# A change to a kernel

A Trainium2 kernel in raw Bass. Each change is traced through the code before it is run; then its result is given, and at the end why.

## The inputs

From the reference program:

~~~python
D_MODEL = 1024
BATCH = 1
SEQ = 512
DEPTH = 2
GRID_W = 64
D_MIX = D_MODEL
ATTN_WIDTH = D_MIX // 2
SSD_WIDTH = D_MIX - ATTN_WIDTH
HEAD_DIM = 64
N_Q_HEADS = ATTN_WIDTH // HEAD_DIM
N_KV_HEADS = 2
KV_WIDTH = N_KV_HEADS * HEAD_DIM
Q_BLOCK = 128
ROPE_THETA = 10000.0
ROPE_AXIS_DIM = HEAD_DIM // 2
SSD_HEAD_DIM = 64
SSD_HEADS = SSD_WIDTH // SSD_HEAD_DIM
SSD_GROUPS = 2
D_STATE = 128
D_CONV = 5
CONV_PAD = D_CONV // 2
CHUNK = 128
CONV_CH = SSD_WIDTH + 2 * SSD_GROUPS * D_STATE
DT_MIN = 0.001
DT_MAX = 0.1
D_IN_PROJ = ATTN_WIDTH + 2 * KV_WIDTH + SSD_WIDTH + CONV_CH + 2 * SSD_HEADS
D_FF = -(-8 * D_MODEL // (3 * 256)) * 256
EPS = 1e-6
SWA_Q_HEADS = 8
SWA_KV_HEADS = 2
WINDOW = 128
BLOCK = 128
DIFF_HEADS = 4
DIFF_QK_DIM = 64
DIFF_V_DIM = 2 * DIFF_QK_DIM
D_FF_2 = ((8 * D_MODEL // 3 + 127) // 128) * 128
CONV_WIDTH = 3
NEG = -1e30
SWA_Q = SWA_Q_HEADS * HEAD_DIM
SWA_KV = SWA_KV_HEADS * HEAD_DIM
DIFF_Q = DIFF_HEADS * 2 * DIFF_QK_DIM
def setup_inputs(seed=0):
    out = dict(first_inputs(seed))
    for name, value in second_inputs(seed + 1).items():
        if name != "x":
            out[name + "_2"] = value
    return out
def setup_inputs(seed=0):
    import zlib
    import numpy as np
    out = dict(_drawn_inputs(seed))
    spreads = {}
    factors = {'q_norm_w': 8.0,
     'k_norm_w': 8.0,
     'norm_ffn_w': 2.749,
     'g_attn_2': 2.987,
     'qn_a_2': 8.0,
     'kn_a_2': 8.0,
     'sink_2': 8.0,
     'qn_b_2': 7.747,
     'kn_b_2': 8.0,
     'lk2_2': 4.905,
     'subln_2': 3.865,
     'g_ffn_2': 3.123,
     'conv_b_2': 4.474}
    for name, (base, spread) in spreads.items():
        noise = np.random.default_rng([zlib.crc32(name.encode()), seed]).standard_normal(out[name].shape)
        drawn = base * np.exp(spread * noise) if base else spread * noise
        out[name] = __import__('jax').numpy.asarray(drawn.astype(out[name].dtype))
    for name, factor in factors.items():
        out[name] = (out[name] * factor).astype(out[name].dtype)
    return out
~~~

## The kernel

This version passes the check below. Parts that the changes do not touch are left out, as marked.

~~~python
from contextlib import ExitStack
import numpy as np
import concourse.bass as bass
from concourse import mybir
F32 = mybir.dt.float32
F32R = mybir.dt.float32r
BF16 = mybir.dt.bfloat16
ALU = mybir.AluOpType
ACT = mybir.ActivationFunctionType
AX = mybir.AxisListType
P = 128
D_MODEL, SEQ, LAYERS = 1024, 512, 2
KT = D_MODEL // P
TB = SEQ // P
HD = 64
D_FF = 2816
FT = D_FF // P
CHUNKS = (4, 6, 6, 6)
COLS = 256
GW = KT * COLS
QUARTERS = D_MODEL // COLS
IN_A, IN_B = 10, 9
KVD = 2 * P + 16
BLOCK = (KT // 2) * P
HALF = SEQ // 2
FIRST, ADDED, SEVEN, DOWN_WIDTH = [0], [0], [], {}
for _lay in range(2 * LAYERS):
    _g = FIRST[-1] + (IN_A if _lay < LAYERS else IN_B) + QUARTERS
    for _n, _size in enumerate(CHUNKS):
        if _n >= 1:
            SEVEN += range(_g, _g + _size) if _lay < LAYERS else range(_g + 1, _g + _size, 2)
        _g += _size
        for _q in range(QUARTERS):
            DOWN_WIDTH[_g + _q] = _size * COLS
        _g += QUARTERS
# ... lines 36 to 41 stand in the diff
NEG = -1e30
HEADS, SSD_STATE = 8, 128
RS = HEADS * HD
A_MIX, A_FFN = 0, 8
A_CW, A_CB = 16, 56
# ... lines 47 to 49 left out
A_FIN = 236
# ... lines 51 to 56 left out
B_CW, B_CB = 539, 539 + 3 * FT
NB = B_CB + FT
# ... lines 59 to 63 left out
def build(nc, weights, params_a, params_b, consts, x_in, x_out):
    with ExitStack() as ctx:
        def sb(name, shape, dt=F32):
            return ctx.enter_context(nc.sbuf_tensor(name, shape, dt))
        def sem(name):
            return ctx.enter_context(nc.semaphore(name))
        def overlay(stack, name, *plans):
# ... lines 71 to 78 left out
            stack.enter_context(nc.sbuf_tensor(name, [P, -(-most // 4)], F32))
# ... lines 80 to 85 left out
        par_b = sb("par_b", [P, LAYERS, NB])
# ... lines 87 to 111 left out
        w_all = [sb(f"w_all{s}", [P, 7 * BLOCK]) for s in range(2)]
# ... lines 113 to 155 left out
        with ExitStack() as stage:
# ... lines 157 to 160 left out
            gate, silu, up = ([stage.enter_context(nc.sbuf_tensor(f"{kind}{j}", [P, width], F32)) for j in range(2)]
# ... lines 162 to 187 left out
        w_in = [sem(f"w_in{s}") for s in range(2)]
# ... lines 189 to 222 left out
        gate_ready, silu_done, prod_done, act_hi_done, act_ready = (
            sem(n) for n in ("gate_ready", "silu_done", "prod_done", "act_hi_done", "act_ready"))
# ... lines 225 to 239 left out
        out_done = sem("out_done")
        t_sum_ready, seven_hi, seven_ready = (sem(n) for n in ("t_sum_ready", "seven_hi", "seven_ready"))
        w_sums_a, w_sums_b, a_hi_done, a_ready = (sem(n) for n in ("w_sums_a", "w_sums_b", "a_hi_done", "a_ready"))
        p1_done, p6_done, p7_done, p4_done = (sem(n) for n in ("p1_done", "p6_done", "p7_done", "p4_done"))
# ... lines 244 to 249 stand in the diff
        def done_with(g, half):
            return 2 * g + half + 1
        def uses(j, g):
            return (g + 1 - j // 2) // 2
        def ffn_first(lay):
            return FIRST[lay] + (IN_A if lay < LAYERS else IN_B) + QUARTERS
        def last_down(g):
            lay = max(n for n in range(2 * LAYERS) if FIRST[n] <= g)
            return g - (FIRST[lay + 1] - QUARTERS)
# ... lines 259 to 261 left out
            return 2 * ((g + t // 2) % 2) + t % 2
        def x_at(lay, tile):
            return ADDED[lay] + tile + 1
        def last_tile(lay, k):
# ... lines 266 to 273 stand in the diff
            return g % 2 if g < FIRST[LAYERS] else 0
        def z_bank(g):
            return 5 + g % 2
        def z_uses(g):
            return sum(1 for q in SEVEN if q < g and q % 2 == g % 2)
        def mix_weight(lay, k):
# ... lines 280 to 283 left out
            return par_b[:, lay - LAYERS, B_MIX + k:B_MIX + k + 1]
        def ffn_weight(lay, k):
            if lay < LAYERS:
                return par_a[:, lay, A_FFN + k:A_FFN + k + 1]
            return par_b[:, lay - LAYERS, B_FFN + k:B_FFN + k + 1]
        block = ctx.enter_context(nc.Block())
        @block.sync
        def _(sp):
# ... lines 292 to 299 left out
            sp.dma_start(par_b[:, :, :], params_b).then_inc(aux_in, 16)
            for g in range(2, TOTAL):
                sp.wait_ge(w_ready, g - 1)
                cols = slice(0, width_of(g))
                sp.dma_start(w_raw[g % 2][:, cols], weights[g][:, cols]).then_inc(w_in[g % 2], 16)
# ... lines 305 to 309 left out
        def _(act):
            def split_hi(g):
                s = g % 2
                act.wait_ge(w_in[s], 16 * (g // 2))
# ... lines 314 to 316 left out
            def split_half(g, part):
                s = g % 2
                act.wait_ge(w_in[s], 16 * (g // 2))
# ... lines 320 to 324 left out
            def split_quarter(lay, g, part):
                s = g % 2
                act.wait_ge(w_in[s], 16 * (g // 2))
# ... lines 328 to 334 left out
            def norm_hi(hi, k, weight):
                nc.scalar.activation(hi[:, k, :], residual[:, k, :], ACT.Identity, scale=weight).then_inc(h_hi_done, 1)
# ... lines 337 to 341 left out
            def final_square(k):
# ... lines 343 to 345 left out
                nc.scalar.activation(out[:, :], residual[:, k, :], ACT.Square,
                                     scale=par_a[:, 0, A_FIN + k:A_FIN + k + 1]).then_inc(sq2_done, 1)
# ... lines 348 to 375 left out
            def evict_tokens(g, parts, squares):
                for half in range(2):
                    act.wait_ge(bank_done, done_with(g, half))
                    src = bank[2 * (g % 2) + half]
                    for t in (2 * half, 2 * half + 1):
                        for c0, width, dst in parts:
                            at = (t % 2) * COLS + c0
                            nc.scalar.activation(dst(t), src[:, at:at + width], ACT.Copy, scale=rstd[:, t:t + 1])
                        at = (t % 2) * COLS
                        last = nc.scalar.activation(squares[:, t, 512:640], src[:, at:at + 128], ACT.Square, scale=rstd[:, t:t + 1])
# ... lines 386 to 388 left out
            def tile_hi(count, base, dst, scale=None):
                act.wait_ge(t_done, base + count + 1)
                kw = {} if scale is None else {"scale": scale}
                nc.scalar.activation(dst, bank[turn_bank(base, count)][:, :], ACT.Identity, **kw).then_inc(t_hi_done, 1)
            def pair_exp(lay, i, par_, width, probs):
# ... lines 394 to 397 left out
                nc.scalar.activation(probs[i % 2][par_][:, 0:width], bank[S_BANKS[i % 2][par_]][:, 0:width], ACT.Exp,
                                     bias=neg_max[:, c:c + 1], accum_out=denom[:, c:c + 1]).then_inc(e_done, 1)
# ... lines 400 to 406 left out
                nc.scalar.activation(r_sb[:, :], bank[3][:, :], ACT.Copy).then_inc(r_taken, 1)
            def out_hi(lay, t, on, hi):
                act.wait_ge(o_free, 4 * lay + t + 1)
# ... lines 410 to 415 stand in the diff
                    act.activation(silu[j][:, :], src, ACT.Silu).then_inc(silu_done, 1)
                    if j == 0:
                        split_hi(g + 2)
                if first is not None:
                    first()
                for j in range(2):
                    act.wait_ge(prod_done, f + j + 1)
                    act.activation(act_hi[:, 2 * i + j, :], up[j][:, :], ACT.Identity).then_inc(act_hi_done, 1)
                split_hi(g + 3)
            def seven_a(g):
                s = g % 2
                act.wait_ge(w_sums_a, ORDER[g] + 1)
                act.wait_ge(bank_done, 2 * (g - 2) + (1 if g - 2 in ORDER else 2))
                nc.scalar.activation(w_hi[s][:, :], w_all[s][:, 0:4 * BLOCK], ACT.Copy).then_inc(a_hi_done, 1)
            def seven_b(g):
                s = g % 2
                act.wait_ge(w_sums_b, ORDER[g] + 1)
                act.wait_ge(bank_done, 2 * (g - 2) + 2)
                nc.scalar.activation(extra(g)[0][:, :], w_all[s][:, 4 * BLOCK:7 * BLOCK], ACT.Copy).then_inc(w_hi_done, 1)
            def prepare(g, whole):
                if g in ORDER:
                    seven_a(g)
                    if whole:
                        seven_b(g)
                else:
                    split_hi(g)
            def whole_inputs_hi(k):
                nc.scalar.activation(h_ffn_hi[:, k, :], h_norm[:, k, :], ACT.Copy).then_inc(seven_hi, 1)
            def input_sums_hi(lay, n):
                act.wait_ge(t_sum_ready, 4 * lay + n + 1)
                m = (0, 2, 1, 3)[n]
                nc.scalar.activation(t_hi[:, m, :, :], t_raw[:, m, :, :], ACT.Copy).then_inc(seven_hi, 1)
            def inputs_hi(m):
                k0, at = ((0, 0), (KT // 2, 0), (KT // 2, HALF))[m]
                nc.scalar.activation(d_hi[:, m, :, :], h_norm[:, k0:k0 + KT // 2, at:at + HALF], ACT.Copy).then_inc(seven_hi, 1)
            def feed_forward_seven(lay):
                g, f = ffn_first(lay), lay * FT
                def all_sums():
                    for n in range(4):
                        input_sums_hi(lay, n)
                plain_pair(lay, False, g, f, 0)
                plain_pair(lay, False, g + 2, f + 2, 1, all_sums)
# ... lines 458 to 462 left out
                for dq in range(QUARTERS):
                    prepare(g + 2, dq < QUARTERS - 1)
                    g += 1
                for chunk, n in list(enumerate(CHUNKS))[1:]:
                    for idx in range(n):
                        q, part = ORDER[g], 3 * (ORDER[g] // 2)
# ... lines 469 to 472 left out
                        if idx % 2 == 1:
                            act.wait_ge(gate_part, q)
                            act.activation(silu[1][:, :], gate[1][:, 1:SEQ + 1], ACT.Silu).then_inc(silu_part, 1)
                        elif idx > 0:
                            act.wait_ge(prod_done, f + 1)
                            act.activation(act_hi[:, idx - 1, :], up[1][:, :], ACT.Identity).then_inc(act_hi_done, 1)
# ... lines 479 to 482 left out
                        if idx % 2 == 1:
                            act.wait_ge(gate_part, q + 1)
                            act.activation(silu[0][:, HALF:SEQ], gate[0][:, 1 + HALF:1 + SEQ], ACT.Silu).then_inc(silu_part, 1)
                        elif idx > 0:
                            act.wait_ge(prod_done, f + 2)
                            act.activation(act_hi[:, idx - 2, :], up[0][:, :], ACT.Identity).then_inc(act_hi_done, 1)
                            f += 2
                        if idx % 2 == 0:
                            act.wait_ge(bank_done, done_with(g, 0))
                            act.activation(silu[0][:, 0:HALF], bank[2 * (g % 2)][:, 0:HALF], ACT.Silu).then_inc(bank_free[2 * (g % 2)], 1)
# ... lines 493 to 495 left out
                    for j in (1, 0):
                        act.wait_ge(prod_done, f + 2 - j)
                        act.activation(act_hi[:, n - 2 + j, :], up[j][:, :], ACT.Identity).then_inc(act_hi_done, 1)
                    f += 2
                    for dq in range(QUARTERS):
                        if chunk + 1 < len(CHUNKS):
                            prepare(g + 2, dq < QUARTERS - 1)
                        else:
                            after_down(lay, g, 2 * dq)
# ... lines 505 to 512 stand in the diff
                    c = tile + j
                    nc.scalar.activation(silu[j][:, :], bank[2 * (g % 2) + j][:, :], ACT.Identity,
# ... lines 515 to 524 stand in the diff
                for dq in range(QUARTERS):
# ... lines 526 to 531 stand in the diff
                    for i in range(n // 2):
                        tile = f - lay * FT
                        middle_tap(g, 0, tile)
                        conv_silu_of(0, f)
                        middle_tap(g, 1, tile)
                        act.wait_ge(p1_done, ORDER[g + 1] + 1)
# ... lines 538 to 542 left out
                        for j in (1, 0):
                            act.wait_ge(prod_done, f + 2 - j)
                            act.activation(act_hi[:, 2 * i + j, :], up[j][:, :], ACT.Identity).then_inc(act_hi_done, 1)
# ... lines 546 to 551 left out
                    for dq in range(QUARTERS):
                        if chunk + 1 < len(CHUNKS):
                            prepare(g + 2, True)
                        elif lay + 1 < 2 * LAYERS:
                            after_down(lay, g, 2 * dq)
# ... lines 557 to 559 left out
            def evict_pair(g, half, dst, func=ACT.Copy, squares=None, free_at=None):
                act.wait_ge(bank_done, done_with(g + 1, half))
                for t in (2 * half, 2 * half + 1):
                    j = pair_bank(g, t)
                    last = nc.scalar.activation(dst(t), bank[j][:, :], func, scale=rstd[:, t:t + 1])
                    if squares is not None:
                        if free_at is not None:
                            act.wait_ge(rope_ready, free_at + 5)
                        last = nc.scalar.activation(squares[:, t, 0:512], bank[j][:, :], ACT.Square, scale=rstd[:, t:t + 1])
# ... lines 569 to 586 left out
            for lay in range(LAYERS):
                g0 = FIRST[lay]
                par = par_a[:, lay, :]
                def evict_kv(half):
                    g = g0 + 2
                    act.wait_ge(bank_done, done_with(g + 1, half))
                    for t in (2 * half, 2 * half + 1):
# ... lines 594 to 596 left out
                        nc.scalar.activation(A["a_squares"][:, t, 512:640], bank[j][:, 0:P], ACT.Square,
                                             scale=rstd[:, t:t + 1]).then_inc(bank_free[j], 1)
# ... lines 599 to 613 left out
                def conv_middle(m):
# ... lines 615 to 620 left out
                    nc.scalar.activation(acc[:, :], pad[:, 2:SEQ + 2], ACT.Identity,
                                         bias=par[:, A_CB + m:A_CB + m + 1],
                                         scale=par[:, A_CW + 16 + m:A_CW + 17 + m]).then_inc(conv_mid, 1)
# ... lines 624 to 765 left out
            for l in range(LAYERS):
# ... lines 767 to 791 left out
                def diff_exp(i, c):
# ... lines 793 to 796 left out
                    nc.scalar.activation(probs[i % 2][c][:, :], bank[DS_BANKS[i % 2][c]][:, :], ACT.Exp,
                                         bias=neg_max[:, n:n + 1], accum_out=denom[:, n:n + 1]).then_inc(de_done, 1)
# ... lines 799 to 846 left out
        def _(dve):
            def split_lo(g):
# ... lines 849 to 851 left out
                nc.vector.tensor_tensor(w_lo[s][:, cols], w_raw[s][:, cols], w_hi[s][:, cols].bitcast(F32),
                                        ALU.subtract).then_inc(w_ready, 1)
            def norm_lo(n, hi, lo, k, weight):
                dve.wait_ge(h_hi_done, 8 * n + k + 1)
                nc.vector.scalar_tensor_tensor(lo[:, k, :], residual[:, k, :], weight,
                                               hi[:, k, :].bitcast(F32), ALU.mult, ALU.subtract).then_inc(h_ready, 1)
            def norm_stats(n):
                dve.wait_ge(stat_done, n + 1)
                if n == 2 * LAYERS:
# ... lines 861 to 863 left out
                    nc.vector.scalar_tensor_tensor(var[:, :], rstd_fin[:, :], EPS, var[:, :], ALU.mult, ALU.add).then_inc(var_ready, 1)
                else:
                    nc.vector.tensor_scalar(var[:, :], bank[4][:, 0:TB], 1.0 / D_MODEL, EPS, ALU.mult, ALU.add).then_inc(var_ready, 1)
            def add_tile(lay, g, half, tile):
                j = 2 * (g % 2) + half
                dve.wait_ge(bank_done, done_with(g, half))
                nc.vector.tensor_tensor(residual[:, tile, :], bank[j][:, :], residual[:, tile, :], ALU.add).then_inc(bank_free[j], 1)
# ... lines 871 to 910 left out
            def rope_stat(squares_at, t, H, col, squares):
# ... lines 912 to 914 left out
                nc.vector.tensor_scalar(ssq[:, t, col:col + H], ssq[:, t, col:col + H], 1.0 / HD, EPS,
                                        ALU.mult, ALU.add).then_inc(hvar_ready, 1)
# ... lines 917 to 938 left out
            def rope_finish(count, t, H, col, sqs, m1, parts):
                dve.drain()
                nc.vector.tensor_tensor(m1[:, 0:H * HD], m1[:, 0:H * HD], sqs[:, 0:H * HD], ALU.add)
# ... lines 942 to 949 left out
            def tile_lo(count, base, hi, lo, scale=None):
                dve.wait_ge(t_hi_done, base + count + 1)
                src = bank[turn_bank(base, count)][:, :]
                if scale is None:
                    nc.vector.tensor_tensor(lo, src, hi.bitcast(F32), ALU.subtract).then_inc(t_free, 1)
                else:
                    nc.vector.scalar_tensor_tensor(lo, src, scale, hi.bitcast(F32), ALU.mult, ALU.subtract).then_inc(t_free, 1)
# ... lines 957 to 971 left out
            def out_lo(lay, t, on, hi, lo):
                dve.wait_ge(o_hi_done, 4 * lay + t + 1)
                ts_ = slice(t * P, (t + 1) * P)
                nc.vector.tensor_tensor(lo[:, :, ts_], on[:, :].rearrange("p (j q) -> p j q", q=P), hi[:, :, ts_].bitcast(F32),
                                        ALU.subtract).then_inc(o_ready, 1)
            def plain_pair(lay, b, g, f, i, c0, first=None):
                for j in range(2):
                    src = 2 * (g % 2) + j
# ... lines 980 to 997 stand in the diff
                for j in range(2):
                    src = 2 * ((g + 1) % 2) + j
                    dve.wait_ge(bank_done, done_with(g + 1, j))
                    nc.vector.tensor_tensor(up[j][:, :], bank[src][:, :], rstd_bc[:, :], ALU.mult).then_inc(bank_free[src], 1)
                    dve.drain()
                    dve.wait_ge(silu_done, plain_tile(lay, f) + j + 1)
                    nc.vector.tensor_tensor(up[j][:, :], up[j][:, :], silu[j][:, :], ALU.mult).then_inc(prod_done, 1)
                for j in range(2):
                    dve.wait_ge(act_hi_done, f + j + 1)
                    nc.vector.tensor_tensor(act_lo[:, 2 * i + j, :], up[j][:, :], act_hi[:, 2 * i + j, :].bitcast(F32),
                                            ALU.subtract).then_inc(act_ready, 1)
                split_lo(g + 3)
# ... lines 1010 to 1016 stand in the diff
                dve.wait_ge(a_hi_done, ORDER[g] + 1)
                nc.vector.tensor_tensor(w_lo[s][:, :], w_all[s][:, 0:4 * BLOCK], w_hi[s][:, :].bitcast(F32), ALU.subtract).then_inc(a_ready, 1)
            def seven_b(g):
                s = g % 2
                dve.wait_ge(w_hi_done, g + 1)
                nc.vector.tensor_tensor(extra(g)[1][:, :], w_all[s][:, 4 * BLOCK:7 * BLOCK], extra(g)[0][:, :].bitcast(F32),
                                        ALU.subtract).then_inc(w_ready, 1)
            def prepare(g, whole):
                if g in ORDER:
                    seven_a(g)
                    if whole:
# ... lines 1028 to 1033 stand in the diff
                                                   ALU.mult, ALU.mult)
                dve.drain()
            def input_sum(m):
                half = KT // 2
                b11, b12 = h_norm[:, 0:half, 0:HALF], h_norm[:, 0:half, HALF:SEQ]
                b21, b22 = h_norm[:, half:KT, 0:HALF], h_norm[:, half:KT, HALF:SEQ]
                t1, t2 = t_raw[:, 0, :, :], t_raw[:, 1, :, :]
# ... lines 1041 to 1047 stand in the diff
                dve.wait_ge(seven_hi, inputs_at(lay) + 4 + m + 1)
                k0, at = ((0, 0), (KT // 2, 0), (KT // 2, HALF))[m]
                nc.vector.tensor_tensor(d_lo[:, m, :, :], h_norm[:, k0:k0 + KT // 2, at:at + HALF], d_hi[:, m, :, :].bitcast(F32),
                                        ALU.subtract).then_inc(seven_ready, 1)
            def first_sum(g):
                dve.wait_ge(p6_done, ORDER[g] + 1)
                dve.wait_ge(p1_copied, ORDER[g] + 1)
                nc.vector.tensor_tensor(u1[half_of(g)], bank[2 * (g % 2) + 1][:, 0:HALF], p1_copy[half_of(g)], ALU.add).then_inc(u1_taken, 1)
            def second_sum(g):
                dve.wait_ge(p7_done, ORDER[g] + 1)
                nc.vector.tensor_tensor(u2, bank[2 * (g % 2) + 1][:, 0:HALF], p1_copy[half_of(g)], ALU.add).then_inc(u2_taken, 1)
                dve.drain()
            def quarter_22(g, to):
                nc.vector.tensor_tensor(to, bank[z_bank(g)][:, 0:HALF], u2, ALU.add).then_inc(c22_taken, 1)
            def quarter_21(g, to):
                j = 2 * (g % 2) + 1
                dve.wait_ge(p4_done, ORDER[g] + 1)
                nc.vector.tensor_tensor(to, bank[j][:, 0:HALF], p1_copy[half_of(g)], ALU.add).then_inc(bank_free[j], 1)
            def quarter_12(g, to):
                dve.wait_ge(bank_done, done_with(g, 1))
                nc.vector.tensor_tensor(to, bank[z_bank(g)][:, 0:HALF], u1[half_of(g)], ALU.add).then_inc(z_free[g % 2], 1)
            def feed_forward_seven(lay):
                def gate_or_up(g):
                    if ORDER[g] % 2 == 0:
                        return [gate[j][:, 1:SEQ + 1] for j in range(2)]
                    return [up[j][:, :] for j in range(2)]
                def last_quarter_rows(g, f):
                    quarter_21(g, gate_or_up(g)[1][:, 0:HALF])
                    if ORDER[g] % 2 == 0:
                        dve.drain().then_inc(gate_part, 1)
                    else:
                        dve.drain()
                        dve.wait_ge(silu_part, 3 * (ORDER[g] // 2) + 2)
                        nc.vector.tensor_tensor(up[1][:, :], up[1][:, :], silu[1][:, :], ALU.mult).then_inc(prod_done, 1)
                    quarter_12(g, gate_or_up(g)[0][:, HALF:SEQ])
                    if ORDER[g] % 2 == 0:
                        dve.drain().then_inc(gate_part, 1)
                    else:
                        dve.drain()
                        dve.wait_ge(silu_part, 3 * (ORDER[g] // 2) + 3)
                        nc.vector.tensor_tensor(up[0][:, HALF:SEQ], up[0][:, HALF:SEQ], silu[0][:, HALF:SEQ], ALU.mult).then_inc(prod_done, 1)
                def first_quarter(g):
                    j = 2 * (g % 2)
                    dve.wait_ge(silu_part, 3 * (ORDER[g] // 2) + 1)
                    dve.wait_ge(bank_done, done_with(g, 0))
                    nc.vector.tensor_tensor(up[0][:, 0:HALF], bank[j][:, 0:HALF], silu[0][:, 0:HALF], ALU.mult).then_inc(bank_free[j], 1)
                def pair_lo(f, tile0):
                    for n, j in enumerate((1, 0)):
                        dve.wait_ge(act_hi_done, f + n + 1)
                        nc.vector.tensor_tensor(act_lo[:, tile0 + j, :], up[j][:, :], act_hi[:, tile0 + j, :].bitcast(F32),
                                                ALU.subtract).then_inc(act_ready, 1)
                g, f = ffn_first(lay), lay * FT
                def last_sums():
                    input_sum(1)
                    dve.drain()
                    input_sum(3)
                    input_sums_lo(lay, 1)
                plain_pair(lay, False, g, f, 0, 0, lambda: normalised_inputs(lay, range(KT // 2)))
                normalised_inputs(lay, range(KT // 2, KT))
                input_sum(0)
                input_sum(2)
                dve.drain()
                plain_pair(lay, False, g + 2, f + 2, 1, 2, last_sums)
                input_sums_lo(lay, 0)
# ... lines 1112 to 1127 stand in the diff
                    for idx in range(n):
                        if idx > 0:
                            second_sum(g - 1)
                            quarter_22(g - 1, gate_or_up(g - 1)[1][:, HALF:SEQ])
                        if 0 < idx < n - 1:
# ... lines 1133 to 1153 left out
                    for dq in range(QUARTERS):
                        if chunk + 1 == len(CHUNKS):
                            after_down(lay, g, 2 * dq)
                        else:
                            for half in range(2):
                                add_tile(lay, g, half, 2 * dq + half)
                            prepare(g + 2, dq < QUARTERS - 1)
                        g += 1
# ... lines 1162 to 1205 stand in the diff
                        outer_taps(g, 0, f)
                        outer_taps(g, 1, f)
                        first_sum(u)
# ... lines 1209 to 1221 stand in the diff
                        nc.vector.tensor_tensor(up[0][:, HALF:SEQ], up[0][:, HALF:SEQ], silu[0][:, HALF:SEQ], ALU.mult).then_inc(prod_done, 1)
                        if 2 * i + 2 < n:
                            seven_a(g + 3)
                        for m, j in enumerate((1, 0)):
                            dve.wait_ge(act_hi_done, f + m + 1)
                            nc.vector.tensor_tensor(act_lo[:, 2 * i + j, :], up[j][:, :], act_hi[:, 2 * i + j, :].bitcast(F32),
                                                    ALU.subtract).then_inc(act_ready, 1)
# ... lines 1229 to 1234 left out
                    for dq in range(QUARTERS):
                        if chunk + 1 == len(CHUNKS) and lay + 1 < 2 * LAYERS:
                            after_down(lay, g, 2 * dq)
                        else:
                            for half in range(2):
                                add_tile(lay, g, half, 2 * dq + half)
                            if g + 2 < TOTAL:
                                prepare(g + 2, True)
# ... lines 1243 to 1249 left out
            for k in range(KT):
# ... lines 1251 to 1255 left out
                nc.vector.tensor_tensor(w_lo[s][:, cols], w_raw[s][:, cols], w_hi[s][:, cols].bitcast(F32),
                                        ALU.subtract).then_inc(w_ready if k % 4 == 3 else first_ready, 1)
# ... lines 1258 to 1264 left out
            for lay in range(LAYERS):
                g0 = FIRST[lay]
# ... lines 1267 to 1274 left out
                nc.vector.tensor_tensor(both_w[:, :], par_a[:, 0, A_FIN:A_FIN + KT], par_b[:, 0, B_MIX:B_MIX + KT], ALU.mult)
# ... lines 1276 to 1350 left out
                nc.vector.tensor_scalar(dt[2], dt[1], 1.0, None, ALU.add).then_inc(dt_v, 1)
# ... lines 1352 to 1425 left out
                def take_y(c):
                    y = A[f"a_y{c % 3}"][:, :]
                    dve.wait_ge(ym_done, 8 * lay + 2 * c + 2)
                    nc.vector.tensor_tensor(y, y, bank[Y_BANKS[c % 2]][:, :], ALU.add).then_inc(y_taken, 1)
# ... lines 1430 to 1435 left out
                def y_var(c):
                    dve.wait_ge(gn_sq, 4 * lay + c + 1)
                    cols = tiny[:, 16 + 2 * c:18 + 2 * c]
                    nc.vector.tensor_scalar(cols, cols, 1.0 / 256, EPS, ALU.mult, ALU.add).then_inc(gn_var, 1)
# ... lines 1440 to 1519 left out
            for l in range(LAYERS):
# ... lines 1521 to 1526 left out
                nc.vector.tensor_reduce(lam[:, 0:2], tiny_wide(B)[:, 0:2 * HD].rearrange("p (j d) -> p j d", j=2), AX.X, ALU.add).then_inc(lam_in, 1)
# ... lines 1528 to 1550 left out
                def key_stat():
# ... lines 1552 to 1555 left out
                    nc.vector.tensor_scalar(cols, cols, 1.0 / HD, EPS, ALU.mult, ALU.add).then_inc(hvar_ready, 1)
# ... lines 1557 to 1631 left out
                def diff_coef(i):
# ... lines 1633 to 1639 left out
                    nc.vector.scalar_tensor_tensor(p1, p2, tiny[:, i:i + 1], p1, ALU.mult, ALU.add).then_inc(dw_done, 1)
# ... lines 1641 to 1647 left out
                def diff_var(t):
                    dve.wait_ge(dsq_done, 4 * l + t + 1)
                    cols = ssq[:, t, 0:4]
                    nc.vector.tensor_scalar(cols, cols, 1.0 / P, EPS, ALU.mult, ALU.add).then_inc(gn_var, 1)
# ... lines 1652 to 1686 left out
        def _(pool):
            nc.gpsimd.memset(neg_half[:, :], -0.5)
            pool.drain()
            def norm(n):
                for k in range(1, KT):
                    pool.wait_ge(sq_done, 8 * n + k + 1)
                    nc.gpsimd.tensor_tensor(sq_sum[:, :], sq_sum[:, :], sq[k % 2][:, :], ALU.add).then_inc(sum_done, 1)
                    if n == 2 * LAYERS:
                        pool.wait_ge(sq2_done, k + 1)
                        nc.gpsimd.tensor_tensor(silu[0][:, :], silu[0][:, :], up[k % 2][:, :], ALU.add).then_inc(sum2_done, 1)
# ... lines 1697 to 1705 left out
            def weight_sums(g):
                s = g % 2
                s1, s2, a11, a12, a22, a21, s4 = (w_all[s][:, n * BLOCK:(n + 1) * BLOCK] for n in range(7))
                pool.wait_ge(w_in[s], 16 * (g // 2))
                nc.gpsimd.tensor_tensor(s1, a21, a22, ALU.add)
                pool.drain()
                nc.gpsimd.tensor_tensor(s2, s1, a11, ALU.subtract).then_inc(w_sums_a, 1)
                if g >= FIRST[LAYERS]:
                    nc.gpsimd.tensor_tensor(a21, a11, a21, ALU.subtract)
                    pool.drain()
                    nc.gpsimd.tensor_tensor(s4, a12, s2, ALU.subtract)
                    pool.drain().then_inc(w_sums_b, 1)
            for lay in range(LAYERS):
# ... lines 1719 to 1745 left out
                pool.wait_ge(bank_done, done_with(FIRST[lay] + 9, 1))
# ... lines 1747 to 1754 left out
                def both_sides(w):
                    pool.wait_ge(dec_ready, 16 * lay + 2 * w + 2)
                    e, e_back = A[f"a_e{w % 2}0"][:, :], A[f"a_e{w % 2}1"][:, :]
                    nc.gpsimd.tensor_tensor(e, e, e_back, ALU.add).then_inc(both_ready, 1)
                for w in range(8):
                    both_sides(w)
                    if w in (5, 7):
                        group_factors(lay, (w - 5) // 2)
                for c in (2, 3):
# ... lines 1764 to 1770 stand in the diff
                norm(2 * lay)
                for n, col in enumerate((0, None, 10, 18)):
                    for t in range(TB):
                        if col is not None:
# ... lines 1775 to 1782 left out
                def split_lo(g):
# ... lines 1784 to 1786 left out
                    for n in range(4):
                        cols = slice(n * GW // 4, (n + 1) * GW // 4)
                        nc.gpsimd.tensor_tensor(w_lo[s][:, cols], w_raw[s][:, cols], w_hi[s][:, cols].bitcast(F32), ALU.subtract)
                    pool.drain().then_inc(w_ready, 1)
                g0 = FIRST[lay]
# ... lines 1792 to 1810 left out
                for g in SEVEN:
                    if FIRST[lay] <= g < FIRST[lay + 1]:
                        weight_sums(g)
        @block.tensor
        def _(pe):
# ... lines 1816 to 2052 left out
            def down(lay, g, t0, size, order):
                for dq in range(QUARTERS):
                    enter(g)
                    for half, ns in ([(0, range(size - 2)), (1, range(size - 2)), (0, (size - 2, size - 1)), (1, (size - 2, size - 1))]
# ... lines 2057 to 2060 left out
                        for n in ns:
                            k = order[n]
                            if dq == 0 and half == 0:
                                pe.wait_ge(act_ready, lay * FT + t0 + n + 1)
# ... lines 2065 to 2086 left out
            def first_products(g, b11):
                x, y, _ = spaces(g)
                pe.wait_ge(a_ready, ORDER[g] + 1)
# ... lines 2090 to 2097 left out
            def second_of_first(g, b21):
                pe.wait_ge(p1_copied, ORDER[g] + 1)
                product(spaces(g)[0], g, A12, *b21, False, True).then_inc(bank_done, 1)
            def second_of_second(g):
                enter(g)
                pe.wait_ge(u1_taken, ORDER[g] + 1)
                product(spaces(g)[1], g, S3, *T3, False, False).then_inc(p7_done, 1)
            def trailing(g, b22):
                _, y, z = spaces(g)
                pe.wait_ge(u2_taken, ORDER[g] + 1)
                product(y, g, A22, *T4, False, True).then_inc(p4_done, 1)
                pe.wait_ge(c22_taken, ORDER[g] + 1)
                product(z, g, S4, *b22, False, True).then_inc(bank_done, 1)
            def feed_forward_seven(lay):
# ... lines 2112 to 2116 left out
                for chunk, size in enumerate(CHUNKS):
                    if chunk == 1:
                        pe.wait_ge(seven_ready, inputs_at(lay + 1))
                    for idx in range(size if chunk >= 1 else 0):
# ... lines 2121 to 2131 left out
                    if chunk >= 1:
                        trailing(g - 1, B22)
                    down(lay, g, t0, size, range(size) if chunk == 0 else [k ^ 1 for k in range(size)])
                    g += QUARTERS
                    t0 += size
            def feed_forward_conv(lay):
                half = KT // 2
                B11, B21, B22 = ((h_ffn_hi[:, k0:k0 + half, at:at + HALF], h_ffn_lo[:, k0:k0 + half, at:at + HALF])
                                 for k0, at in ((0, 0), (half, 0), (half, HALF)))
                g, t0 = ffn_first(lay), 0
                for i in range(2):
                    plain_groups(lay, g, i == 0)
# ... lines 2144 to 2154 stand in the diff
                        second_of_second(u)
                        second_of_first(u, B21)
                        trailing(u, B22)
                        g += 2
                    down(lay, g, t0, size, range(size) if chunk == 0 else [k ^ 1 for k in range(size)])
                    g += QUARTERS
                    t0 += size
            for lay in range(LAYERS):
                g0 = FIRST[lay]
# ... lines 2164 to 2496 left out
def _constants():
# ... lines 2498 to 2517 left out
    chunk, side, head = (row // 16) % 2, (row // 8) % 2, row % 8
# ... lines 2519 to 2546 left out
    for chunk, n in enumerate(CHUNKS):
# ... lines 2548 to 2558 left out
def kernel(**inputs):
# ... lines 2560 to 2574 left out
    for l in range(LAYERS):
        cw = i["conv_w"][l]
# ... lines 2577 to 2582 left out
    for l in range(LAYERS):
        li = 0.8 - 0.6 * math.exp(-0.3 * l)
        cw = i["conv_w_2"][l]
# ... lines 2586 to 2599 left out
~~~

## The check

Each version is built for the chip and then run in the instruction-level simulator with its race detector on. The run must end, and the outputs must be finite and agree with the reference within bounds. A version can fail by a data race, a semaphore race, a deadlock, NaN or inf, wrong values, a read of memory that it has not written, or a refusal by the build. The simulator fills memory that was never written with NaN and refuses most reads of bytes that still belong to an earlier tile.

## Change 1, to the kernel above

~~~diff
--- before.py
+++ after.py
@@ -36,6 +36,7 @@
     FIRST.append(_g)
     ADDED.append(ADDED[-1] + KT * (1 + len(CHUNKS)))
 ORDER = {g: n for n, g in enumerate(SEVEN)}
+OPENING = [FIRST[_lay] + IN_A + 2 * QUARTERS + CHUNKS[0] for _lay in range(LAYERS)]
 TOTAL = FIRST[-1]
 EPS = 1e-6
 SMALLEST = 1e-37
@@ -244,6 +245,7 @@
         p1_copied, u1_taken, u2_taken, c22_taken = (sem(n) for n in ("p1_copied", "u1_taken", "u2_taken", "c22_taken"))
         z_free = [sem(f"z_free{n}") for n in range(2)]
         gate_part, silu_part = sem("gate_part"), sem("silu_part")
+        gate_raw = sem("gate_raw")
         tap_done, taps_done, conv_silu_done = sem("tap_done"), sem("taps_done"), sem("conv_silu_done")
         def first_cols(k):
             return slice((k % 4) * GW // 4, (k % 4 + 1) * GW // 4)
@@ -266,8 +268,10 @@
             return ADDED[lay + 1] - ADDED[lay] - KT + k
         def plain_tile(lay, f):
             return CHUNKS[0] * lay + f - lay * FT
-        def conv_tile(lay, f):
-            return (FT - CHUNKS[0]) * (lay - LAYERS) + f - lay * FT - CHUNKS[0]
+        def conv_tile(f):
+            return f - LAYERS * FT
+        def later_tile(f):
+            return f - LAYERS * FT - CHUNKS[0] * (f // FT - LAYERS + 1)
         def inputs_at(lay):
             return 7 * lay if lay <= LAYERS else 7 * LAYERS + 12 * (lay - LAYERS)
         def half_of(g):
@@ -410,6 +414,13 @@
                 nc.scalar.activation(hi[:, :, t * P:(t + 1) * P], on[:, :].rearrange("p (j q) -> p j q", q=P),
                                      ACT.Identity).then_inc(o_hi_done, 1)
             def plain_pair(lay, b, g, f, i, first=None):
+                if b:
+                    for j in range(2):
+                        act.wait_ge(gate_raw, f - LAYERS * FT - (lay - LAYERS) * (FT - CHUNKS[0]) + j + 1)
+                        c = f - lay * FT + j
+                        nc.scalar.activation(silu[j][:, :], gate[j][:, 1:SEQ + 1], ACT.Identity,
+                                             bias=par_b[:, lay - LAYERS, B_CB + c:B_CB + c + 1],
+                                             scale=par_b[:, lay - LAYERS, B_CW + FT + c:B_CW + FT + c + 1]).then_inc(tap_done, 1)
                 for j in range(2):
                     act.wait_ge(gate_ready, plain_tile(lay, f) + j + 1)
                     src = silu[j][:, :] if b else gate[j][:, 1:SEQ + 1]
@@ -505,8 +516,8 @@
                         g += 1
             def feed_forward_conv(lay):
                 g, f = ffn_first(lay), lay * FT
-                def all_sums():
-                    for n in range(4):
+                def first_sums():
+                    for n in range(2):
                         input_sums_hi(lay, n)
                 def middle_tap(g, j, tile):
                     act.wait_ge(bank_done, done_with(g, j))
@@ -515,10 +526,10 @@
                                          bias=par_b[:, lay - LAYERS, B_CB + c:B_CB + c + 1],
                                          scale=par_b[:, lay - LAYERS, B_CW + FT + c:B_CW + FT + c + 1]).then_inc(tap_done, 1)
                 def conv_silu_of(j, f):
-                    act.wait_ge(taps_done, conv_tile(lay, f) + j + 1)
+                    act.wait_ge(taps_done, later_tile(f) + j + 1)
                     act.activation(silu[j][:, :], silu[j][:, :], ACT.Silu).then_inc(conv_silu_done, 1)
                 plain_pair(lay, True, g, f, 0)
-                plain_pair(lay, True, g + 2, f + 2, 1, all_sums)
+                plain_pair(lay, True, g + 2, f + 2, 1, first_sums)
                 g += 4
                 f += 4
                 act.wait_ge(bank_done, 2 * (g - 1) + 2)
@@ -526,6 +537,9 @@
                     if dq < 2:
                         for k in range(4 * dq, 4 * dq + 4):
                             whole_inputs_hi(k)
+                    if dq == 2:
+                        for n in (2, 3):
+                            input_sums_hi(lay, n)
                     prepare(g + 2, True)
                     g += 1
                 for chunk, n in list(enumerate(CHUNKS))[1:]:
@@ -980,18 +994,18 @@
                     dve.wait_ge(bank_done, done_with(g, j))
                     nc.vector.tensor_tensor(gate[j][:, 1:SEQ + 1], bank[src][:, :], rstd_bc[:, :], ALU.mult).then_inc(bank_free[src], 1)
                     if b:
-                        dve.drain()
+                        dve.drain().then_inc(gate_raw, 1)
+                    else:
+                        dve.drain().then_inc(gate_ready, 1)
+                if b:
+                    for j in range(2):
                         c = c0 + j
                         cw = [par_b[:, lay - LAYERS, B_CW + tap * FT + c:B_CW + tap * FT + c + 1] for tap in range(3)]
-                        cb = par_b[:, lay - LAYERS, B_CB + c:B_CB + c + 1]
                         s_ = silu[j][:, :]
-                        nc.vector.tensor_scalar(s_, gate[j][:, 1:SEQ + 1], cw[1], cb, ALU.mult, ALU.add)
-                        dve.drain()
+                        dve.wait_ge(tap_done, conv_tile(f) + j + 1)
                         nc.vector.scalar_tensor_tensor(s_, gate[j][:, 0:SEQ], cw[0], s_, ALU.mult, ALU.add)
                         dve.drain()
                         nc.vector.scalar_tensor_tensor(s_, gate[j][:, 2:SEQ + 2], cw[2], s_, ALU.mult, ALU.add).then_inc(gate_ready, 1)
-                    else:
-                        dve.drain().then_inc(gate_ready, 1)
                 split_lo(g + 2)
                 if first is not None:
                     first()
@@ -1010,7 +1024,7 @@
             def seven_a(g):
                 s = g % 2
                 _, s2, a11, a12, _, a21, s4 = (w_all[s][:, n * BLOCK:(n + 1) * BLOCK] for n in range(7))
-                if g < FIRST[LAYERS]:
+                if g < FIRST[LAYERS] and g not in OPENING:
                     dve.wait_ge(w_sums_a, ORDER[g] + 1)
                     nc.vector.tensor_tensor(a21, a11, a21, ALU.subtract)
                     nc.vector.tensor_tensor(s4, a12, s2, ALU.subtract).then_inc(w_sums_b, 1)
@@ -1028,6 +1042,16 @@
                         seven_b(g)
                 else:
                     split_lo(g)
+            def all_weight_sums(g):
+                s = g % 2
+                s1, s2, a11, a12, a22, a21, s4 = (w_all[s][:, n * BLOCK:(n + 1) * BLOCK] for n in range(7))
+                dve.wait_ge(w_in[s], 16 * (g // 2))
+                nc.vector.tensor_tensor(s1, a21, a22, ALU.add)
+                dve.drain()
+                nc.vector.tensor_tensor(s2, s1, a11, ALU.subtract).then_inc(w_sums_a, 1)
+                nc.vector.tensor_tensor(a21, a11, a21, ALU.subtract)
+                dve.drain()
+                nc.vector.tensor_tensor(s4, a12, s2, ALU.subtract).then_inc(w_sums_b, 1)
             def normalised_inputs(lay, ks):
                 for k in ks:
                     nc.vector.scalar_tensor_tensor(h_norm[:, k, :], residual[:, k, :], ffn_weight(lay, k), rstd_bc[:, :],
@@ -1041,7 +1065,7 @@
                 first, second = ((b12, b11), (b22, t1), (b22, b12), (b21, t2))[m]
                 nc.vector.tensor_tensor(t_raw[:, m, :, :], first, second, ALU.subtract).then_inc(t_sum_ready, 1)
             def input_sums_lo(lay, n):
-                dve.wait_ge(seven_hi, inputs_at(lay) + n + 1)
+                dve.wait_ge(seven_hi, inputs_at(lay) + n + 1 + (KT if lay >= LAYERS and n >= 2 else 0))
                 m = (0, 2, 1, 3)[n]
                 nc.vector.tensor_tensor(t_lo[:, m, :, :], t_raw[:, m, :, :], t_hi[:, m, :, :].bitcast(F32), ALU.subtract).then_inc(seven_ready, 1)
             def inputs_lo(lay, m):
@@ -1112,16 +1136,22 @@
                 g += 4
                 f += 4
                 for dq in range(QUARTERS):
+                    if dq < 2:
+                        prepare(g + 2, True)
                     if dq == 0:
                         input_sums_lo(lay, 2)
+                    if dq == 2:
+                        all_weight_sums(g + 2)
                     for half in range(2):
                         add_tile(lay, g, half, 2 * dq + half)
-                    prepare(g + 2, dq < QUARTERS - 1)
                     if dq == 0:
                         input_sums_lo(lay, 3)
                         inputs_lo(lay, 0)
                     if dq == 1:
                         inputs_lo(lay, 1)
+                    if dq >= 2:
+                        prepare(g + 2, dq == 2)
+                    if dq == 2:
                         inputs_lo(lay, 2)
                     g += 1
                 for chunk, n in list(enumerate(CHUNKS))[1:]:
@@ -1162,44 +1192,43 @@
             def feed_forward_conv(lay):
                 g, f = ffn_first(lay), lay * FT
                 def whole_inputs_lo(k):
-                    dve.wait_ge(seven_hi, inputs_at(lay) + 4 + k + 1)
+                    dve.wait_ge(seven_hi, inputs_at(lay) + 2 + k + 1)
                     nc.vector.tensor_tensor(h_ffn_lo[:, k, :], h_norm[:, k, :], h_ffn_hi[:, k, :].bitcast(F32), ALU.subtract).then_inc(seven_ready, 1)
                 def outer_taps(g, j, f):
                     c = f - lay * FT + j
                     src, s_ = bank[2 * (g % 2) + j], silu[j]
                     before, after = (par_b[:, lay - LAYERS, B_CW + tap * FT + c:B_CW + tap * FT + c + 1] for tap in (0, 2))
-                    dve.wait_ge(tap_done, conv_tile(lay, f) + j + 1)
+                    dve.wait_ge(tap_done, conv_tile(f) + j + 1)
                     nc.vector.scalar_tensor_tensor(s_[:, 1:SEQ], src[:, 0:SEQ - 1], before, s_[:, 1:SEQ], ALU.mult, ALU.add)
                     dve.drain()
                     nc.vector.scalar_tensor_tensor(s_[:, 0:SEQ - 1], src[:, 1:SEQ], after, s_[:, 0:SEQ - 1],
                                                    ALU.mult, ALU.add).then_inc(bank_free[2 * (g % 2) + j], 1)
                     dve.drain().then_inc(taps_done, 1)
-                def last_sums():
-                    input_sum(1)
-                    dve.drain()
-                    input_sum(3)
-                    input_sums_lo(lay, 0)
                 plain_pair(lay, True, g, f, 0, 0, lambda: normalised_inputs(lay, range(KT // 2)))
                 normalised_inputs(lay, range(KT // 2, KT))
                 input_sum(0)
                 input_sum(2)
                 dve.drain()
-                plain_pair(lay, True, g + 2, f + 2, 1, 2, last_sums)
-                input_sums_lo(lay, 1)
+                plain_pair(lay, True, g + 2, f + 2, 1, 2)
                 g += 4
                 f += 4
                 for dq in range(QUARTERS):
-                    if dq == 0:
-                        input_sums_lo(lay, 2)
+                    prepare(g + 2, True)
+                    if dq < 2:
+                        for k in range(4 * dq, 4 * dq + 4):
+                            whole_inputs_lo(k)
                     for half in range(2):
                         add_tile(lay, g, half, 2 * dq + half)
-                    prepare(g + 2, True)
-                    if dq == 0:
-                        input_sums_lo(lay, 3)
-                    if dq in (0, 1):
-                        for k in range(4 * dq, 4 * dq + 4):
-                            whole_inputs_lo(k)
+                    if dq == 1:
+                        input_sum(1)
+                        dve.drain()
+                        input_sum(3)
+                    if dq == 2:
+                        for n in (0, 1):
+                            input_sums_lo(lay, n)
                     g += 1
+                for n in (2, 3):
+                    input_sums_lo(lay, n)
                 for chunk, n in list(enumerate(CHUNKS))[1:]:
                     for i in range(n // 2):
                         u = g + 1
@@ -1209,13 +1238,13 @@
                         split_lo(g + 2)
                         second_sum(u)
                         quarter_22(u, up[1][:, HALF:SEQ])
-                        dve.wait_ge(conv_silu_done, conv_tile(lay, f) + 1)
+                        dve.wait_ge(conv_silu_done, later_tile(f) + 1)
                         dve.wait_ge(bank_done, done_with(u, 0))
                         nc.vector.tensor_tensor(up[0][:, 0:HALF], bank[2 * (u % 2)][:, 0:HALF], silu[0][:, 0:HALF],
                                                 ALU.mult).then_inc(bank_free[2 * (u % 2)], 1)
                         quarter_21(u, up[1][:, 0:HALF])
                         dve.drain()
-                        dve.wait_ge(conv_silu_done, conv_tile(lay, f) + 2)
+                        dve.wait_ge(conv_silu_done, later_tile(f) + 2)
                         nc.vector.tensor_tensor(up[1][:, :], up[1][:, :], silu[1][:, :], ALU.mult).then_inc(prod_done, 1)
                         quarter_12(u, up[0][:, HALF:SEQ])
                         dve.drain()
@@ -1764,7 +1793,7 @@
                     group_factors(lay, c)
                 norm(2 * lay + 1)
                 for g in SEVEN:
-                    if FIRST[lay] <= g < FIRST[lay + 1]:
+                    if FIRST[lay] <= g < FIRST[lay + 1] and g not in OPENING:
                         weight_sums(g)
             for l in range(LAYERS):
                 lay = l + LAYERS
@@ -2144,11 +2173,13 @@
                     g += 2
                 for chunk, size in enumerate(CHUNKS):
                     if chunk == 1:
-                        pe.wait_ge(seven_ready, inputs_at(lay + 1))
+                        pe.wait_ge(seven_ready, inputs_at(lay) + KT)
                     for i in range(size // 2 if chunk >= 1 else 0):
                         enter(g)
                         for j in range(2):
                             feature_half(g, j, h_ffn_hi, h_ffn_lo, KT)
+                        if chunk == 1 and i == 0:
+                            pe.wait_ge(seven_ready, inputs_at(lay + 1))
                         u = g + 1
                         first_products(u, B11)
                         middle_product(u)
~~~

### Trace

1. The diff, hunk by hunk.
 - `OPENING`: one group index for each of the first two layers.
 - `gate_raw`: a new semaphore.
 - `conv_tile(f)` is redefined, and `later_tile(f)` is new.
 - ACT `plain_pair`: for `b`, a middle tap into `silu[j]`, counted on `tap_done`.
 - ACT `feed_forward_conv`: sums 0 and 1 first, the whole inputs, then sums 2 and 3.
 - DVE `plain_pair`: the outer taps now wait on `tap_done`.
 - DVE `seven_a`: skips its sums for `OPENING`. The new `all_weight_sums` writes `w_all[s]` and increments `w_sums_a` and `w_sums_b`.
 - `input_sums_lo`: a new count on `seven_hi`.
 - DVE `feed_forward_seven` and `feed_forward_conv`: `prepare` and the input sums are reordered.
 - Pool: skips `weight_sums` for `OPENING`.
 - PE: waits for `seven_ready` in two stages.

2. Value of `OPENING`. For lay 0, `ffn_first` = 0+10+4 = 14. Chunk 0 takes 4 groups and 4 down quarters, so chunk 1 opens at 22. `FIRST + IN_A + 2*QUARTERS + CHUNKS[0]` = 0+10+8+4 = 22, which is `SEVEN[0]`, so `ORDER` is 0. In the DVE dq loop g starts at 18. At dq=2, g=20 and `all_weight_sums(22)` hits exactly this group. Layer 1 has the same shape. The index is right.

3. Middle tap in `plain_pair`. For lay 2 and f=44 the `gate_raw` waits are 1 and 2, and at f=46 they are 3 and 4. For lay 3 and f=66 the value is 66-44-18 = 4, so the waits are 5 and 6. DVE makes 4 increments per layer, which agrees. Can ACT overwrite `silu[j]` while the previous pair's product still reads it? DVE issues the next pair's `gate[j]` write and its `dve.drain().then_inc(gate_raw, 1)` after those products, so this closes.

4. Counts of `tap_done`. All 22 tiles of a conv layer now increment it, and `conv_tile(f) = f - 44` gives waits of 1 at f=44, 5 at f=48 and 23 at f=66. `taps_done` counts only the 18 later tiles: `later_tile(48)` = 48-44-4 = 0, and `later_tile(70)` = 70-44-8 = 18. Both agree. ACT needs both `gate_raw` values before its SiLUs, and DVE produces both before its first `tap_done` wait, so there is no cycle.

5. Conv input sums. `seven_hi` runs in ACT order as 2 sums, 8 whole inputs, 2 sums. `whole_inputs_lo` waits at offset 2+k+1. `input_sums_lo` waits at 1 and 2 for n=0,1, and at 3+8=11 and 12 for n=2,3. `seven_ready` collects 8 whole inputs first, so PE's `inputs_at(lay) + KT` covers `h_ffn_lo`, and the later wait for 12 precedes `first_products`. `input_sum(1)` and a drain precede `input_sum(3)` at dq=1, and ACT takes them at dq=2. Does that form a cycle? ACT's dq=0 and dq=1 work needs nothing from DVE's dq=2, so DVE reaches the sums.

6. Hazards inside `all_weight_sums`. `s1` is drained before `s2` reads it. The write of `a21` follows the drained read of it. `s2` and `a21` are drained before `s4`. The operands are fp32 SBUF blocks starting at partition 0, legal for the Vector engine. `w_sums_b` for groups of layers 0 and 1 still comes only from DVE: one increment at 22 here, with `seven_a` skipping it, then one for each later group. That semaphore keeps its order.

7. Can `prepare` moved ahead of `add_tile` block? At dq=0, `split_lo(20)` needs the high half of 20 and so group 18's weights to be released. PE's group 18 needs banks released in `plain_pair` and the `act_ready` values given there, not the adds of 18. At dq=2, `prepare(22)` comes after `add_tile(20)`, and PE's group 20 needs the adds of 18, done at dq=0. No cycle shows in the printed lines.

8. `w_sums_a` for lay 0. The increments were all on Pool before, in the order 22, 23, 24. Now 22 comes from DVE: `nc.vector.tensor_tensor(s2, s1, a11, ALU.subtract).then_inc(w_sums_a, 1)`. Group 23 still comes from Pool: `nc.gpsimd.tensor_tensor(s2, s1, a11, ALU.subtract).then_inc(w_sums_a, 1)`. The consumer is ACT `seven_a(22)`, waiting `w_sums_a >= 1`. Is Pool's increment for 23 held behind DVE's for 22?

9. Pool's conditions for 23. After `norm(2*lay+1)` its first non-skipped group is 23. `weight_sums(23)` waits only `w_in[1] >= 16*11`, the load of 23. The loader does `sp.wait_ge(w_ready, g - 1)`, that is 22 for g=23, reached when groups 0 to 21 are split. Group 21's `w_ready` comes from DVE's `prepare(21)` at dq=1.

10. After that increment DVE still has the two `add_tile` calls of group 19, which wait on `bank_done`, and then `inputs_lo(lay, 1)`. Only after these does it reach `all_weight_sums(22)` at dq=2. The load of 23 and Pool's two operations can proceed during that time. Nothing in 23's chain waits for the DVE sums of 22: `w_all[1]` and `w_all[0]` are different buffers, and Pool waits on neither `w_sums_a` nor `w_ready`.

11. Could something else order them? The load of 24 waits `w_ready >= 23`, so Pool's sums for 24 do follow group 22. That protects the third increment and not the second. The conflicting pair is exactly DVE's first and Pool's first. ACT's `wait_ge(w_sums_a, 1)` can be met by either. If Pool's comes first, ACT copies `w_all[0][:, 0:4*BLOCK]` into `w_hi[0]` while `s1` and `s2` are unwritten for this group. ACT's other wait, `bank_done` for group 20, tells nothing of DVE's position after the adds of 18, so it does not close the gap. Layer 1 repeats this between its `OPENING` and the next group.

12. Which kind is met first? The unordered pair of increments exists on every schedule, while the resulting early read of `w_all[0]` needs Pool to win. The load and the slower Pool operations may well let DVE win in time, and the values would then be right, but the order is still unproved. Everything before layer 0's feed-forward is unchanged, and the conv changes come later and close by count. The forecast is a semaphore race on `w_sums_a`, with a data race on `w_all[0]` as the second possibility.

Verdict before the run: it fails with a semaphore race (chance of passing: 14 in 100).

### Result

The version failed with a semaphore race.

~~~text
SemaphoreRace: Pool (I-8932) increments semaphore 226:w_sums_a from 1 to 2 and is not ordered after Activation (I-1065)'s wait for it >= 1, which can be met by DVE (I-4590) (incremented it to 1) and also by this update: on hardware the wait may pass after either.
~~~

## Trying a fix

Step 11 found this: Pool (I-8932) raises `w_sums_a` from 1 to 2 for group 23, unordered with DVE (I-4590) for group 22, which Activation (I-1065) awaits at >= 1. Pool's first increment after each `OPENING` group must follow DVE's; a Pool wait supplies that in both layers.

~~~diff
--- before.py
+++ after.py
@@ -1795,4 +1795,6 @@
                 for g in SEVEN:
                     if FIRST[lay] <= g < FIRST[lay + 1] and g not in OPENING:
+                        if g - 1 in OPENING:
+                            pool.wait_ge(w_sums_a, ORDER[g])
                         weight_sums(g)
             for l in range(LAYERS):
~~~

Pool's wait for 1 in layer 0, and for 19 in layer 1, can be met only with DVE's increment, so Pool's next increment follows every one that Activation's wait counted. DVE reaches that increment without needing Pool's sums for the following group, so no cycle should arise. The remaining risk is a second fault in the reordered inputs or in overlays among lines left out. Chance of passing: 84 in 100.

The patched version failed with a data race.

~~~text
RaceCondition: Single-core race (core 0)
READ(h_norm) without proper synchronization with prior op WRITE(e_lo0) which is DVE instruction #371, but this READ is only synchronized with DVE instructions through #369.
Prior Instruction I-4603 : DVE TensorTensor wait:S[w_hi_done]>=23 out=[dt.float32r@e_lo0_set:[[1536, 128], [1, 1536]]] in=[dt.float32@w_all0_set+2048:[[3584, 128], [1, 1536]], dt.float32@e_hi0_set:[[1536, 128], [1, 1536]]] op=AluOpType.subtract  update:S[w_ready]++1
Current Instruction I-4605 : DVE TensorTensor wait:S[seven_hi]>=7 out=[dt.float32r@d_lo_set+2048:[[3072, 128], [1, 1024]]] in=[dt.float32@h_norm_set+2304:[[4096, 128], [512, 4], [1, 256]], dt.float32@d_hi_set+2048:[[3072, 128], [1, 1024]]] op=AluOpType.subtract  update:S[seven_ready]++1
~~~

### A second try, on top of the first

The first fault is gone: the run passes `w_sums_a` and stops at a data race it hid. DVE I-4603 is `seven_b(22)`, writing `e_lo0`. DVE I-4605 is `inputs_lo(lay, 2)`, reading `h_norm` from +2304; likely the left-out overlay puts them on common bytes. The change moved that read from dq=1 to after `prepare(22)` at dq=2, so it takes overwritten inputs; a drain would not restore them. `all_weight_sums(22)` also raises `w_sums_b`, which frees Activation's write of the extra high half. The read must precede DVE's write, so it returns to dq=1. The conv path leaves `input_sums_lo` for n=2,3 after the dq=3 `seven_b`. Whether `t_raw` shares those bytes is not printed; moving them to dq=2 puts them ahead of that write in DVE order.

~~~diff
--- before.py
+++ after.py
@@ -1150,8 +1150,7 @@
                     if dq == 1:
                         inputs_lo(lay, 1)
+                        inputs_lo(lay, 2)
                     if dq >= 2:
                         prepare(g + 2, dq == 2)
-                    if dq == 2:
-                        inputs_lo(lay, 2)
                     g += 1
                 for chunk, n in list(enumerate(CHUNKS))[1:]:
@@ -1225,9 +1224,7 @@
                         input_sum(3)
                     if dq == 2:
-                        for n in (0, 1):
+                        for n in range(4):
                             input_sums_lo(lay, n)
                     g += 1
-                for n in (2, 3):
-                    input_sums_lo(lay, n)
                 for chunk, n in list(enumerate(CHUNKS))[1:]:
                     for i in range(n // 2):
~~~

`inputs_lo(lay, 2)` now reads `h_norm` before `w_sums_b` rises and before `seven_b(22)` writes. Its wait for `seven_hi` at 7 is the one it had at dq=1 before the change. In the conv path DVE's dq=2 `prepare` already waits for an Activation split issued after sums 2 and 3, so no cycle arises, and all counts keep their order. A further overlay clash in the reordered conv inputs could still show. Chance of passing: 77 in 100.

The patched version passed the check.

The run confirms that Pool's wait and the earlier `inputs_lo(lay, 2)` leave no fault that the check finds; the patched version was not run on a chip. The patch cures both faults. It gives up an overlap: Pool's sums for the group after an opening one wait for DVE's `s2`, though only their increment must. The conv hunk guesses at a left-out overlay, and no run tested it alone. "`seven_hi` at 7" holds for layer 0; layer 1 waits for 14.

## Why change 1 failed

The rule that decides the first fault: an update that could also meet a wait must be ordered after that wait, or after the increments that the wait counted. Before the change Pool alone incremented `w_sums_a`, in group order, and that protected it.

The runs showed a second fault. The message pairs a read of `h_norm` with an earlier write of `e_lo0`, so the two share bytes. Where two buffers share bytes, the last read of the old contents of those bytes must come before the first write of the new to them. Both instructions are DVE's, and here the program places the read after the write; a drain between them would satisfy the ordering but leave the read with the new contents. Before the change `inputs_lo(lay, 2)` stood at dq=1, ahead of the `prepare` that reuses the bytes.

A chip could be harmed by the first fault (not run): if Pool came first, ACT could copy `w_all[0]` before DVE had written `s1` and `s2`.

The trace in hindsight. The forecast was right for the first message. Steps 8 to 11 decided it, and their thresholds hold when recounted. Step 12's remark that DVE may win in time was a guess; the message shows DVE first in that run. Its clause that the values would then be right was false: with DVE first, `inputs_lo(lay, 2)` still came after `seven_b(22)` had written over its inputs. Its second possibility, the early read of `w_all[0]`, follows from the same fault. The patched version does not have it, since DVE's increment must now come before Pool's. The data race that did follow was another one. Step 1 lists the reordering of `prepare`, but step 7 asks only whether it can block, and no step asks whether `prepare(22)` writes over inputs still to be read. Step 7 rested partly on left-out PE and ACT lines; the patched version ran to the end, so no deadlock arose in that run.

To carry over. When a change moves some of one engine's increments of a counting semaphore to another engine, check for each wait whether each of the two producers' next increment that the wait does not count is ordered after the wait, or after the increments that the wait counts; if neither holds, add one of these orders, or give the moved work its own semaphore and renumber the old waits. When it also reorders work, check each read and write whose place changes against the accesses to buffers that may share its bytes.
